# A change to a kernel

A Trainium2 kernel in raw Bass. Each change is traced through the code before it is run; then its result is given, and at the end why.

## The inputs

From the reference program:

~~~python
D_MODEL = 1024
BATCH = 1
SEQ = 512
DEPTH = 1
N_ATTN_HEADS = 8
ATTN_HEAD_DIM = 64
ATTN_WIDTH = N_ATTN_HEADS * ATTN_HEAD_DIM
Q_BLOCK = 128
FORGET_BIAS_OFFSET = 3.0
N_SGU_GROUPS = 8
SGU_GROUP_DIM = 64
SGU_WIDTH = N_SGU_GROUPS * SGU_GROUP_DIM
CHUNK = 128
N_BRANCHES = 2
D_FF = 2816
RMS_EPS = 1e-6
LN_EPS = 1e-5
IN_SIZES = (ATTN_WIDTH, ATTN_WIDTH, ATTN_WIDTH, N_ATTN_HEADS, SGU_WIDTH, SGU_WIDTH, N_BRANCHES * D_MODEL)
IN_WIDTH = sum(IN_SIZES)
SPLIT_POINTS = tuple(sum(IN_SIZES[:i + 1]) for i in range(len(IN_SIZES) - 1))
kernel_name = "macaron_fox_sgu_gated_hybrid"
_drawn_inputs = setup_inputs
def setup_inputs(seed: int = 0) -> dict:
    key = jax.random.key(seed)
    ks = jax.random.split(key, 20)
    f32 = jnp.float32
    def nrm(k, shape, scale):
        return jax.random.normal(k, shape, f32) * scale
    L = DEPTH
    return {
        "x": nrm(ks[0], (BATCH, SEQ, D_MODEL), 1.0),
        "ffn1_norm": 1.0 + nrm(ks[1], (L, D_MODEL), 0.05),
        "ffn1_w_in": nrm(ks[2], (L, D_MODEL, 2 * D_FF), D_MODEL ** -0.5),
        "ffn1_w_out": nrm(ks[3], (L, D_FF, D_MODEL), D_FF ** -0.5),
        "mix_norm": 1.0 + nrm(ks[4], (L, D_MODEL), 0.05),
        "w_in": nrm(ks[5], (L, D_MODEL, IN_WIDTH), D_MODEL ** -0.5),
        "b_forget": FORGET_BIAS_OFFSET + nrm(ks[6], (L, N_ATTN_HEADS), 0.1),
        "b_gate": nrm(ks[7], (L, N_BRANCHES * D_MODEL), 0.1),
        "sgu_ln_gain": 1.0 + nrm(ks[8], (L, SGU_WIDTH), 0.05),
        "sgu_ln_bias": nrm(ks[9], (L, SGU_WIDTH), 0.05),
        "sgu_w_spatial": nrm(ks[10], (L, N_SGU_GROUPS, CHUNK, CHUNK), CHUNK ** -0.5),
        "sgu_b_spatial": 1.0 + nrm(ks[11], (L, N_SGU_GROUPS, CHUNK), 0.1),
        "w_up_attn": nrm(ks[12], (L, ATTN_WIDTH, D_MODEL), ATTN_WIDTH ** -0.5),
        "w_up_sgu": nrm(ks[13], (L, SGU_WIDTH, D_MODEL), SGU_WIDTH ** -0.5),
        "w_out": nrm(ks[14], (L, D_MODEL, D_MODEL), D_MODEL ** -0.5),
        "ffn2_norm": 1.0 + nrm(ks[15], (L, D_MODEL), 0.05),
        "ffn2_w_in": nrm(ks[16], (L, D_MODEL, 2 * D_FF), D_MODEL ** -0.5),
        "ffn2_w_out": nrm(ks[17], (L, D_FF, D_MODEL), D_FF ** -0.5),
        "final_norm": 1.0 + nrm(ks[18], (D_MODEL,), 0.05),
    }
def setup_inputs(seed=0):
    import zlib
    import numpy as np
    out = dict(_drawn_inputs(seed))
    spreads = {}
    factors = {'b_forget': 53.872,
     'b_gate': 3.461,
     'sgu_ln_gain': 5.337,
     'sgu_ln_bias': 5.196,
     'ffn2_norm': 3.132}
    for name, (base, spread) in spreads.items():
        noise = np.random.default_rng([zlib.crc32(name.encode()), seed]).standard_normal(out[name].shape)
        drawn = base * np.exp(spread * noise) if base else spread * noise
        out[name] = __import__('jax').numpy.asarray(drawn.astype(out[name].dtype))
    for name, factor in factors.items():
        out[name] = (out[name] * factor).astype(out[name].dtype)
    return out
~~~

## The kernel

This version passes the check below. Parts that the changes do not touch are left out, as marked.

~~~python
from contextlib import ExitStack
import concourse.bass as bass
from concourse import mybir
F32 = mybir.dt.float32
F32R = mybir.dt.float32r
BF16 = mybir.dt.bfloat16
ACT = mybir.ActivationFunctionType
ALU = mybir.AluOpType
AXX = mybir.AxisListType.X
P = 128
D = 1024
T = 512
KD = D // P
TB = T // P
FF = 2816
NF = FF // P
HEADS, DH = 8, 64
AW = HEADS * DH
KA = AW // P
GROUPS, GC = 8, 64
SW = GROUPS * GC
NG = 2 * D // P
# ... lines 23 to 30 left out
RING = 4
FIN_IT = NF // 2
FIN_U, FIN_P = 4 * FIN_IT, 2 * FIN_IT
FOUT_U, FOUT_P = NF, NF // 2
FFN_U, FFN_P = FIN_U + FOUT_U, FIN_P + FOUT_P
MIX_U, MIX_P = 52, 26
U_MIX, P_MIX = FFN_U, FFN_P
U_FFN = [0, FFN_U + MIX_U]
P_FFN = [0, FFN_P + MIX_P]
R_Q, R_K, R_V, R_VG, R_U, R_G, R_UA, R_UG, R_O = 0, 4, 8, 12, 16, 20, 36, 40, 44
S_FFN1, S_MIX, S_FFN2, S_FINAL = range(4)
def build(nc, x, ffn1_norm, ffn1_w_in, ffn1_w_out, mix_norm, w_in, b_forget, b_gate, sgu_ln_gain, sgu_ln_bias,
# ... lines 43 to 51 left out
    with ctx:
# ... lines 53 to 55 left out
        def at(name, shape, dt, offset):
            return nc.alloc_sbuf_tensor_at(name, shape, dt, offset=offset)
# ... lines 58 to 65 left out
        xh = place("xh", [P, KD, T], F32R)
        xl = place("xl", [P, KD, T], F32R)
        raw = [place(f"raw{i}", [P, 2048]) for i in range(2)]
        wh = [place(f"wh{i}", [P, 1024], F32R) for i in range(RING)]
        wl = [place(f"wl{i}", [P, 1024], F32R) for i in range(RING)]
        work = [place(f"work{i}", [P, T]) for i in range(5)]
# ... lines 72 to 79 left out
        rows = place("rows", [48, P])
# ... lines 81 to 90 left out
        bforget = place("bforget", [HEADS, 1])
        lf_tok = place("lf_tok", [P, TB, HEADS])
        shared = used[0]
        kib = 1024
        act_h = at("act_h", [P, NF * T], F32R, shared)
        act_l = at("act_l", [P, NF * T], F32R, shared + NF * T * 4)
# ... lines 97 to 101 left out
        attn_h = at("attn_h", [P, KA, T], F32R, shared)
        attn_l = at("attn_l", [P, KA, T], F32R, shared + 16 * kib)
        v_tok = at("v_tok", [P, TB, AW], F32, shared + 32 * kib)
        vn = at("vn", [P, TB, SW], F32, shared + 40 * kib)
        sgu_l = at("sgu_l", [P, KA, T], F32R, shared + 40 * kib)
        uT = at("uT", [P, KA, T], F32, shared + 48 * kib)
        sgu_h = at("sgu_h", [P, KA, T], F32R, shared + 48 * kib)
        wsT = at("wsT", [P, GROUPS, P], F32, shared + 56 * kib)
        gates = at("gates", [P, NG, T], F32, shared + 60 * kib)
        g0 = shared + 60 * kib
        wsp = at("wsp", [P, GROUPS, P], F32, g0)
        lng = at("lng", [P, SW], F32, g0 + 4 * kib)
        lnb = at("lnb", [P, SW], F32, g0 + 6 * kib)
# ... lines 115 to 120 stand in the diff
        bank = [ctx.enter_context(nc.psum_tensor(f"bank{i}", [P, 512], F32)) for i in range(8)]
        def sem(name):
# ... lines 123 to 128 stand in the diff
        unit_used = sem("unit_used")
        block_ready = sem("block_ready")
        h_done = sem("h_done")
        xh_done = sem("xh_done")
        xl_done = sem("xl_done")
        sq_done = sem("sq_done")
        sqsum_done = sem("sqsum_done")
# ... lines 136 to 146 left out
        al_done = sem("al_done")
# ... lines 148 to 169 left out
        vg_evac = sem("vg_evac")
        vn_scaled = sem("vn_scaled")
        vn_done = sem("vn_done")
# ... lines 173 to 176 left out
        wsT_done = sem("wsT_done")
        mix_ready = sem("mix_ready")
        mix_evac = sem("mix_evac")
        sgu_prod = sem("sgu_prod")
        sgu_h_done = sem("sgu_h_done")
# ... lines 182 to 190 left out
        attn_done = sem("attn_done")
        gate_evac = sem("gate_evac")
        sig_done = sem("sig_done")
        upa_ready = sem("upa_ready")
        upa_evac = sem("upa_evac")
        upg_ready = sem("upg_ready")
        upg_evac = sem("upg_evac")
        m_done = sem("m_done")
        mh_done = sem("mh_done")
        ml_done = sem("ml_done")
# ... lines 201 to 218 left out
        def half_columns(slot, half):
            return raw[slot][:, :].rearrange("p (k n) -> p k n", k=KD)[:, :, half * P:(half + 1) * P]
# ... lines 221 to 224 left out
        def mixer_source(r):
            p = P_MIX + r // 2
            columns = r < R_V or R_U <= r < R_UA
            part = half_columns if columns else half_rows
# ... lines 229 to 231 left out
            return half_rows(p % 2, n % 2), p % 2, p // 2 + 1, False
        def ffn_in_source(e, c):
            p = P_FFN[e] + c % 2
# ... lines 235 to 241 stand in the diff
            part, buf, count, columns = source
            dve.wait_ge(hi_done, u + 1)
            hi = wh[slot][:, :].bitcast(F32)
            lo = wl[slot][:, :]
# ... lines 246 to 248 left out
            nc.vector.tensor_tensor(lo, part, hi, ALU.subtract).then_inc(lo_done, 1)
        def source_of(u):
            for e in range(2):
                n = u - U_FFN[e]
# ... lines 253 to 255 left out
                    return ffn_out_source(e, n - FIN_U)
            return mixer_source(u - U_MIX)
        def hi_unit(act, u):
# ... lines 259 to 265 stand in the diff
        N_ITEMS = len(ITEMS)
        block = ctx.enter_context(nc.Block())
        @block.sync
        def _(sp):
            for t in range(TB):
                sp.dma_start(x_in[:, t, :], x[0, t * P:(t + 1) * P, :]).then_inc(x_loaded[t], 16)
            def load(p, src, needs=None):
                if needs is not None:
# ... lines 274 to 284 stand in the diff
                w = ffn_w_out[e]
                u1, p1 = u0 + FIN_U, p0 + FIN_P
                load(p1, w[:, 0:2, :], u1 - 1)
                load(p1 + 1, w[:, 2:4, :], u1)
                with sp.Fori(1, FOUT_P // 2) as i:
# ... lines 290 to 296 stand in the diff
                     mix_w_in[:, 0:4, C_VG:C_VG + SW], mix_w_in[:, 4:8, C_VG:C_VG + SW],
                     cols(C_U, 256), cols(C_U + 256, 256)]
# ... lines 299 to 302 left out
            for n, src in enumerate(pairs):
                load(P_MIX + n, src, U_MIX + 2 * n - 2)
                if n == 9:
                    sp.wait_ge(c_done, 2)
                    sp.wait_ge(ones_rows, 2)
                    sp.wait_ge(qk_evac, 4)
# ... lines 309 to 315 stand in the diff
                sp.dma_start(out[0, t * P:(t + 1) * P, :], y_tok[:, t, :]).then_inc(stored, 16)
# ... lines 317 to 326 stand in the diff
            nc.gpsimd.memset(maskb[:, :], 0.0).then_inc(const_step, 1)
            pool.wait_ge(const_step, 4)
# ... lines 329 to 363 left out
            for t in range(TB):
                pool.wait_ge(vn_scaled, t + 1)
                nc.gpsimd.tensor_tensor(vtmp[t % 2][:, :], vn[:, t, :], lng[:, :], ALU.mult).then_inc(vn_mid, 1)
                pool.wait_ge(vn_mid, t + 1)
                nc.gpsimd.tensor_tensor(vn[:, t, :], vtmp[t % 2][:, :], lnb[:, :], ALU.add).then_inc(vn_done, 1)
            sum_squares(S_FFN2)
            sum_squares(S_FINAL)
        @block.scalar
        def _(act):
            step = [0]
            def link(ins):
# ... lines 375 to 389 stand in the diff
            def root(n):
                act.wait_ge(inv_done, n)
                nc.scalar.activation(ny[:, :], nt[:, :], ACT.Sqrt).then_inc(sqrt_done, 1)
            def ffn(e):
                s = 0 if e == 0 else 2
                u0 = U_FFN[e]
                hi_unit(act, u0 + 3)
                root(1 + s + (1 if e else 0))
# ... lines 398 to 406 stand in the diff
                        nc.scalar.activation(dst, work[2][:, :], ACT.Copy).then_inc(ah_done, 1)
                with act.Fori(0, FIN_IT - 1) as m:
                    def ahead(c):
                        source = ffn_in_source(e, c)
                        act.wait_ge(unit_used, m * 4 + used(u0 + c))
                        split_hi(act, source, (u0 + c) % RING, m + (source[2] + 1))
                    body(m, ahead)
                body(FIN_IT - 1, lambda c: hi_unit(act, u0 + FIN_U + c))
                u1 = u0 + FIN_U
                with act.Fori(1, FOUT_U // 4) as i:
                    for c in range(4):
                        source = ffn_out_source(e, c)
                        act.wait_ge(unit_used, i * 4 + used(u1 + c - RING))
# ... lines 420 to 433 stand in the diff
                hi_unit(act, U_MIX + r)
            act.wait_ge(f_logit, 1)
# ... lines 436 to 438 left out
            for r in range(8, 16):
                hi_unit(act, U_MIX + r)
            for t in range(TB):
                wait_unit(act, U_MIX + R_VG - 1)
# ... lines 443 to 447 left out
            for t in range(TB):
                wait_unit(act, U_MIX + R_U - 1)
                nc.scalar.activation(vn[:, t, :], bank[VG_BANK[t]][:, :], ACT.Gelu,
                                     scale=rtok[:, t:t + 1]).then_inc(vg_evac, 1)
            root(3)
            for r in range(20, 24):
                hi_unit(act, U_MIX + r)
# ... lines 455 to 463 stand in the diff
                if n >= 2:
                    act.wait_ge(pv_done, n - 1)
                nc.scalar.activation(work[2 + n % 2][:, 0:width], bank[6 + n % 2][:, 0:width],
                                     ACT.Copy).then_inc(pt_evac, 1)
            def attn_hi(b):
                act.wait_ge(pv_done, 8 * b + 8)
                nc.scalar.activation(attn_h[:, b, :], bank[b % 2][:, :], ACT.Copy).then_inc(attn_h_done, 1)
            for n in range(N_ITEMS):
                width = (ITEMS[n][1] + 1) * P
                act.wait_ge(max_done, n + 1)
                nc.scalar.activation(work[n % 2][:, 0:width], bank[4 + n % 2][:, 0:width], ACT.Exp,
                                     bias=negmax[:, n % 2:n % 2 + 1], scale=SCALE,
# ... lines 476 to 481 stand in the diff
                    hi_unit(act, U_MIX + R_G + 4 + n // 2)
            pt_copy(N_ITEMS - 1)
            attn_hi(KA - 1)
            for g in range(NG):
# ... lines 486 to 505 stand in the diff
            act.wait_ge(rtok_done, 5)
            for t in range(TB):
                act.wait_ge(yT_ready, TB + t + 1)
                nc.scalar.activation(y_tok[:, t, T:D], bank[4 + t][:, :], ACT.Copy,
                                     scale=rtok[:, t:t + 1]).then_inc(y1_evac, 1)
        @block.vector
        def _(dve):
            step = [0]
            def link(ins):
# ... lines 515 to 527 stand in the diff
                    else:
                        half = 1.0 if s == S_FFN2 else 0.5
                        nc.vector.scalar_tensor_tensor(h[:, d, :], bank[d][:, :], half, h[:, d, :],
                                                       op0=ALU.mult, op1=ALU.add).then_inc(h_done, 1)
                    if d >= 1 and s != S_FINAL:
                        lo(d - 1)
                if s != S_FINAL:
                    lo(KD - 1)
            def rsqrt_tail(n):
# ... lines 537 to 540 left out
                nc.vector.tensor_tensor(rtok[:, :] if n != 3 else nv[:, :], ny[:, :], nt[:, :],
                                        ALU.mult).then_inc(rtok_done, 1)
# ... lines 543 to 553 left out
            def ffn(e):
                s = 0 if e == 0 else 2
                u0 = U_FFN[e]
                lo_unit(dve, u0 + 3)
                token_rstd(s, 1 + s + (1 if e else 0))
                row_rstd(s)
                def body(m, ahead):
                    for jj in range(2):
                        n = (m * 2) + (NF * e + jj + 1)
                        dve.wait_ge(unit_used, m * 4 + used(u0 + 2 * jj + 1))
                        nc.vector.tensor_tensor(work[0][:, :], bank[2 * jj][:, :], rstd[:, :],
                                                ALU.mult).then_inc(g_scaled, 1)
                        nc.vector.tensor_tensor(work[1][:, :], bank[2 * jj + 1][:, :], rstd[:, :],
                                                ALU.mult).then_inc(u_scaled, 1)
                        ahead(2 * jj)
                        dve.wait_ge(u_scaled, n)
                        dve.wait_ge(silu_done, n)
                        nc.vector.tensor_tensor(work[2][:, :], work[0][:, :], work[1][:, :],
                                                ALU.mult).then_inc(a_done, 1)
                        ahead(2 * jj + 1)
                        dve.wait_ge(ah_done, n)
                        at_n = bass.ds(m * (2 * T) + jj * T, T)
                        nc.vector.tensor_tensor(act_l[:, at_n], work[2][:, :], act_h[:, at_n].bitcast(F32),
                                                ALU.subtract).then_inc(al_done, 1)
                with dve.Fori(0, FIN_IT - 1) as m:
                    body(m, lambda c: split_lo(dve, ffn_in_source(e, c), m * 4 + (u0 + 4 + c), (u0 + c) % RING))
                body(FIN_IT - 1, lambda c: lo_unit(dve, u0 + FIN_U + c))
                u1 = u0 + FIN_U
                with dve.Fori(1, FOUT_U // 4) as i:
                    for c in range(4):
                        split_lo(dve, ffn_out_source(e, c), i * 4 + (u1 + c), (u1 + c) % RING)
                for n in range(FOUT_U // 4 * 4, FOUT_U):
                    lo_unit(dve, u1 + n)
# ... lines 587 to 599 stand in the diff
                lo_unit(dve, U_MIX + r)
            row_rstd(S_MIX)
# ... lines 602 to 606 left out
            def evac_duo(n, dst):
                wait_unit(dve, U_MIX + 2 * n + 1)
                b0 = 2 * (n % 3)
                for a in range(2):
                    for half in range(2):
                        lanes = slice(half * DH, half * DH + DH)
                        last = nc.vector.tensor_tensor(dst[0:DH, 4 * (n % 2) + 2 * a + half, :],
# ... lines 614 to 651 left out
            for t in range(TB):
                nc.vector.tensor_scalar(vn[:, t, :], vn[:, t, :], lnmv[:, t, 0:1], nv[:, t:t + 1],
                                        ALU.subtract, ALU.mult).then_inc(vn_scaled, 1)
            for n in range(2):
                wait_unit(dve, U_MIX + R_U + 2 * n + 1)
                for a in range(2):
                    nc.vector.tensor_tensor(uT[:, 2 * n + a, :], bank[2 + 2 * n + a][:, :], rstd[:, :],
                                            ALU.mult).then_inc(u_evac, 1)
                if n == 0:
                    for half in range(2):
                        dve.wait_ge(wsT_ready, half + 1)
                        nc.vector.tensor_tensor(wsT[:, 4 * half:4 * half + 4, :],
                                                bank[half][:, :].rearrange("p (g t) -> p g t", g=4),
                                                tri[:, 0:P].unsqueeze(1).broadcast_to((P, 4, P)),
# ... lines 666 to 685 stand in the diff
                nc.vector.tensor_tensor(attn_l[:, b, :], bank[b % 2][:, :], attn_h[:, b, :].bitcast(F32),
                                        ALU.subtract).then_inc(attn_done, 1)
            for n in range(N_ITEMS):
# ... lines 689 to 692 left out
                nc.vector.tensor_scalar(negmax[:, i:i + 1], rowmax[:, i:i + 1], -SCALE, None,
                                        ALU.mult).then_inc(max_done, 1)
                if i == 0 and n >= 2:
                    g = n // 2 - 1
                    wait_unit(dve, U_MIX + R_G + g)
# ... lines 698 to 707 stand in the diff
            nc.vector.tensor_tensor(gates[:, NG - 1, :], bank[2 + (NG - 1) % 2][:, :], rstd[:, :],
# ... lines 709 to 726 stand in the diff
                                        ALU.subtract).then_inc(ml_done, 1)
            for d in range(KD):
                dve.wait_ge(upg_ready, d + 1)
# ... lines 730 to 748 stand in the diff
            dve.wait_ge(rtok_done, 5)
            for t in range(TB):
                dve.wait_ge(yT_ready, t + 1)
                nc.vector.tensor_scalar(y_tok[:, t, 0:T], bank[t][:, :], rtok[:, t:t + 1], None,
                                        ALU.mult).then_inc(y0_evac, 1)
        @block.tensor
        def _(pe):
            def three(dst, sh, sl, mh, ml, start, stop):
                nc.tensor.matmul(dst, sh, mh, start=start, stop=False)
                nc.tensor.matmul(dst, sh, ml, start=False, stop=False)
                return nc.tensor.matmul(dst, sl, mh, start=False, stop=stop)
            def duo(u, slot, banks, s=None, hooks=()):
                for k in range(KD):
                    if s is not None:
                        pe.wait_ge(xl_done, KD * s + k + 1)
                    for i in range(2):
                        if k == 0:
                            pe.wait_ge(lo_done, u + (i + 1))
                        w = (slot + i) % RING
                        last = three(bank[banks[i]][:, :], wh[w][:, k * P:(k + 1) * P], wl[w][:, k * P:(k + 1) * P],
                                     xh[:, k, :], xl[:, k, :], k == 0, k == KD - 1)
                        if k == KD - 1:
                            last.then_inc(unit_used, 1)
# ... lines 772 to 788 stand in the diff
                for t in range(TB):
                    last = nc.tensor.matmul(bank[7][:, t:t + 1], sqsum[:, t * P:(t + 1) * P], tri[:, P:P + 1],
                                            start=True, stop=True)
                last.then_inc(var_ready, 1)
            def spread(n):
                pe.wait_ge(rtok_done, n)
                for t in range(TB):
                    last = nc.tensor.matmul(bank[7][:, t * P:(t + 1) * P], rtok[:, t:t + 1].broadcast_to((P, P)),
                                            ident[:, :], start=True, stop=True)
                last.then_inc(rbc_ready, 1)
            def ffn(e):
                s = S_FFN1 if e == 0 else S_FFN2
                u0 = U_FFN[e]
                u1 = u0 + FIN_U
                pe.wait_ge(h_done, KD * s + 2)
                duo(u0, u0 % RING, (0, 1), s)
                pe.wait_ge(h_done, KD * s + 4)
                duo(u0 + 2, (u0 + 2) % RING, (2, 3), None,
                    ((0, lambda: variance(s)), (3, lambda: spread(1 if e == 0 else 4))))
                with pe.Fori(1, FIN_IT) as m:
# ... lines 809 to 818 stand in the diff
                    elif d == 2:
# ... lines 820 to 843 stand in the diff
            duo(U, U % RING, (0, 1), S_MIX)
            pe.wait_ge(h_done, KD * S_MIX + 4)
            duo(U + 2, (U + 2) % RING, (2, 3), None, ((0, lambda: variance(S_MIX)), (3, lambda: spread(2))))
            pe.wait_ge(wf_split, 1)
            for k in range(KD):
                nc.tensor.matmul(bank[6][:, :], wf_all[:, k, :], xh[:, k, :], start=(k == 0), stop=False)
                last = nc.tensor.matmul(bank[6][:, :], wf_all[:, k, :], xl[:, k, :], start=False, stop=(k == KD - 1))
            last.then_inc(f_ready, 1)
            duo(U + R_K, (U + R_K) % RING, (4, 5))
            def transpose_logf():
                pe.wait_ge(logf_done, 1)
                for t in range(TB):
                    last = nc.tensor.transpose(bank[6][:, t * HEADS:(t + 1) * HEADS], fz[0][:, t * P:(t + 1) * P],
# ... lines 857 to 892 left out
            def transpose_spatial():
                pe.wait_ge(small_loaded, 16 * (3 + GROUPS))
                pe.wait_ge(vg_evac, 2)
                for g in range(GROUPS):
                    last = nc.tensor.transpose(bank[g // 4][:, (g % 4) * P:(g % 4 + 1) * P], wsp[:, g, :],
                                               ident[:, :])
                    if g % 4 == 3:
                        last.then_inc(wsT_ready, 1)
            pe.wait_ge(v_evac, 2)
# ... lines 902 to 917 stand in the diff
                if n >= 2:
                    pe.wait_ge(exp_done, n - 1)
                dst = bank[4 + n % 2]
                nc.tensor.matmul(dst[:, 0:width], qa[0:DH + 2, hd, i * P:width], ka[0:DH + 2, hd, 0:width],
                                 start=True, stop=False)
                nc.tensor.matmul(dst[:, i * P:width], identb[:, :], maskb[:, :], start=False,
                                 stop=True).then_inc(s_ready, 1)
            def transposes(n):
# ... lines 926 to 928 left out
                for j in range(ITEMS[n][1] + 1):
                    last = nc.tensor.transpose(bank[6 + n % 2][:, j * P:(j + 1) * P],
                                               work[n % 2][:, j * P:(j + 1) * P], ident[:, :])
                last.then_inc(pt_ready, 1)
            def values(n):
# ... lines 934 to 939 left out
                for j in range(i + 1):
                    last = nc.tensor.matmul(bank[b % 2][half * DH:(half + 1) * DH, i * P:(i + 1) * P],
# ... lines 942 to 945 left out
            def gate_half(n):
# ... lines 947 to 949 left out
                if n % 2 == 0:
                    pe.wait_ge(lo_done, u + 1)
                    if g >= 2:
                        pe.wait_ge(gate_evac, g - 1)
                for k in range(n % 2 * 4, n % 2 * 4 + 4):
                    last = three(bank[2 + g % 2][:, :], wh[w][:, k * P:(k + 1) * P], wl[w][:, k * P:(k + 1) * P],
                                 xh[:, k, :], xl[:, k, :], k == 0, k == KD - 1)
                if n % 2 == 1:
                    last.then_inc(unit_used, 1)
            pe.wait_ge(qk_evac, 4)
# ... lines 960 to 967 stand in the diff
                if n >= 1:
                    transposes(n - 1)
                if n < N_ITEMS:
# ... lines 971 to 973 left out
            def upa_bank(d):
                if d in (2, 3):
                    pe.wait_ge(gate_evac, NG + d - 3)
                elif d in (4, 6):
# ... lines 978 to 1001 stand in the diff
                                           y_feat[:, d, t * P:(t + 1) * P], ident[:, :])
            pe.wait_ge(h_done, KD * S_FINAL + 4)
            for d in range(4):
                pe.wait_ge(y_done, d + 1)
                for t in range(TB):
                    last = back(0, t, d)
                    if d == 3:
                        last.then_inc(yT_ready, 1)
            pe.wait_ge(h_done, KD * S_FINAL + KD)
            for d in range(4, KD):
                pe.wait_ge(y_done, d + 1)
                for t in range(3):
                    last = back(1, t, d)
# ... lines 1015 to 1038 left out
~~~

## The check

Each version is built for the chip and then run in the instruction-level simulator with its race detector on. The run must end, and the outputs must be finite and agree with the reference within bounds. A version can fail by a data race, a semaphore race, a deadlock, NaN or inf, wrong values, a read of memory that it has not written, or a refusal by the build. The simulator fills memory that was never written with NaN and refuses most reads of bytes that still belong to an earlier tile.

## Change 1, to the kernel above

~~~diff
--- before.py
+++ after.py
@@ -115,6 +115,7 @@
         bsp = at("bsp", [P, KA, P], F32, g0 + 8 * kib)
         wf = at("wf", [P, KD, HEADS], F32, g0 + 10 * kib)
         wf_all = at("wf_all", [P, KD, P], F32R, g0 + 11 * kib)
+        sgu_p = at("sgu_p", [P, KA, T], F32, g0 + 11 * kib)
         fz = [at(f"fz{i}", [HEADS, T], F32, g0 + (15 + 2 * i) * kib) for i in range(6)]
         vtmp = [at(f"vtmp{i}", [P, T], F32, g0 + (27 + 2 * i) * kib) for i in range(2)]
         assert shared + 92 * kib <= nc.sbuf_usable_end, (shared + 92 * kib, nc.sbuf_usable_end)
@@ -123,6 +124,7 @@
             return ctx.enter_context(nc.semaphore(name))
         x_loaded = [sem(f"x_loaded{t}") for t in range(TB)]
         rows_loaded = sem("rows_loaded")
+        first_loaded = [sem(f"first_loaded{i}") for i in range(2)]
         raw_loaded = [sem(f"raw_loaded{i}") for i in range(2)]
         hi_done = sem("hi_done")
         lo_done = sem("lo_done")
@@ -235,7 +237,10 @@
             return half_columns(p % 2, c // 2), p % 2, p // 2 + 1, True
         def split_hi(act, source, slot, loads):
             part, buf, count, columns = source
-            act.wait_ge(raw_loaded[buf], loads * 16)
+            if isinstance(loads, int) and loads == 0:
+                act.wait_ge(first_loaded[buf], 16)
+            else:
+                act.wait_ge(raw_loaded[buf], loads * 16)
             dst = tiles(wh[slot]) if columns else wh[slot][:, :]
             nc.scalar.activation(dst, part, ACT.Copy).then_inc(hi_done, 1)
         def split_lo(dve, source, u, slot):
@@ -259,7 +264,7 @@
             source = source_of(u)
             if u >= RING:
                 wait_unit(act, u - RING)
-            split_hi(act, source, u % RING, source[2])
+            split_hi(act, source, u % RING, 0 if u < 2 else source[2])
         def lo_unit(dve, u):
             split_lo(dve, source_of(u), u, u % RING)
         ITEMS = [(hd, i) for hd in range(HEADS) for i in range(TB)]
@@ -274,11 +279,18 @@
                     sp.wait_ge(lo_done, needs)
                 dst = raw[p % 2][:, :].rearrange("p (k n) -> p k n", k=src.shape[1])
                 sp.dma_start(dst, src).then_inc(raw_loaded[p % 2], 16)
-            def ffn(e, needs0, needs1):
+            def ffn(e):
                 u0, p0 = U_FFN[e], P_FFN[e]
                 w = ffn_w_in[e]
-                load(p0, w[:, :, 0:256], needs0)
-                load(p0 + 1, w[:, :, FF:FF + 256], needs1)
+                if e == 0:
+                    for half in range(2):
+                        for i in range(2):
+                            c0 = i * FF + half * P
+                            sp.dma_start(half_columns(i, half), w[:, :, c0:c0 + P])\
+                                .then_inc(raw_loaded[i] if half else first_loaded[i], 16)
+                else:
+                    load(p0, w[:, :, 0:256], u0 - 2)
+                    load(p0 + 1, w[:, :, FF:FF + 256], u0)
                 with sp.Fori(1, FIN_IT) as m:
                     load(p0, w[:, :, bass.ds(m * 256, 256)], m * 4 + (u0 - 1))
                     load(p0 + 1, w[:, :, bass.ds(m * 256 + FF, 256)], m * 4 + u0)
@@ -290,7 +302,7 @@
                     load(p1, w[:, bass.ds(i * 4, 2), :], i * 4 + (u1 - 2))
                     load(p1 + 1, w[:, bass.ds(i * 4 + 2, 2), :], i * 4 + u1)
                 load(p1 + FOUT_P - 1, w[:, NF - 2:NF, :], u1 + NF - 4)
-            ffn(0, None, None)
+            ffn(0)
             cols = lambda c, n: mix_w_in[:, :, c:c + n]
             pairs = [cols(C_Q, 256), cols(C_Q + 256, 256), cols(C_K, 256), cols(C_K + 256, 256),
                      mix_w_in[:, 0:4, C_V:C_V + AW], mix_w_in[:, 4:8, C_V:C_V + AW],
@@ -309,7 +321,7 @@
                     for hd in range(HEADS):
                         sp.dma_start(qa[DH:DH + 1, hd, :], fz[4][hd:hd + 1, :]).then_inc(c_rows, 16)
                         sp.dma_start(ka[DH + 1:DH + 2, hd, :], fz[5][hd:hd + 1, :]).then_inc(c_rows, 16)
-            ffn(1, U_FFN[1] - 2, U_FFN[1])
+            ffn(1)
             for t in range(TB):
                 sp.wait_ge(y0_evac, t + 1)
                 sp.wait_ge(y1_evac, t + 1)
@@ -317,10 +329,6 @@
             sp.wait_ge(stored, 16 * TB)
         @block.gpsimd
         def _(pool):
-            for n, (v, k) in enumerate(((ffn1_norm[0], 8), (mix_norm[0], 8), (ffn2_norm[0], 8), (final_norm, 8),
-                                        (b_gate[0], 16))):
-                pool.dma_start(rows[8 * n:8 * n + k, :], v.rearrange("(k p) -> k p", p=P)).then_inc(rows_loaded, 16)
-            pool.dma_start(bforget[:, :], b_forget[0].rearrange("(h a) -> h a", a=1)).then_inc(rows_loaded, 16)
             nc.gpsimd.memset(ident[:, :], 0.0).then_inc(const_step, 1)
             nc.gpsimd.memset(identb[:, :], 0.0).then_inc(const_step, 1)
             nc.gpsimd.memset(tri[:, :], 1.0).then_inc(const_step, 1)
@@ -375,15 +383,17 @@
                 step[0] += 1
                 ins.then_inc(act_step, 1)
                 act.wait_ge(act_step, step[0])
-            def prepare(s):
+            def prepare(s, between=None):
                 for d in range(KD):
+                    if d == 2 and between is not None:
+                        between()
                     act.wait_ge(h_done, KD * s + d + 1)
                     gain = gains[:, KD * s + d:KD * s + d + 1]
                     dst = y_feat[:, d, :] if s == S_FINAL else xh[:, d, :]
                     done = y_done if s == S_FINAL else xh_done
                     nc.scalar.activation(dst, h[:, d, :], ACT.Copy, scale=gain).then_inc(done, 1)
                     if d >= 2:
-                        act.wait_ge(sqsum_done, (KD - 1) * s + d - 1)
+                        act.wait_ge(sqsum_done, (KD - 1) * s + max(1, d - 2))
                     elif s > 0:
                         act.wait_ge(sqsum_done, (KD - 1) * s)
                     nc.scalar.activation(squares[d % 2][:, :], h[:, d, :], ACT.Square).then_inc(sq_done, 1)
@@ -398,9 +408,9 @@
                 def body(m, ahead):
                     for jj in range(2):
                         n = (m * 2) + (NF * e + jj + 1)
-                        ahead(2 * jj)
                         act.wait_ge(g_scaled, n)
                         nc.scalar.activation(work[0][:, :], work[0][:, :], ACT.Silu).then_inc(silu_done, 1)
+                        ahead(2 * jj)
                         ahead(2 * jj + 1)
                         act.wait_ge(a_done, n)
                         dst = act_h[:, bass.ds(m * (2 * T) + jj * T, T)]
@@ -420,14 +430,18 @@
                         split_hi(act, source, (u1 + c) % RING, i + source[2])
                 for n in range(FOUT_U // 4 * 4, FOUT_U):
                     hi_unit(act, u1 + n)
+            for n, (v, k) in enumerate(((ffn1_norm[0], 8), (mix_norm[0], 8), (ffn2_norm[0], 8), (final_norm, 8),
+                                        (b_gate[0], 16))):
+                act.dma_start(rows[8 * n:8 * n + k, :], v.rearrange("(k p) -> k p", p=P)).then_inc(rows_loaded, 16)
+            act.dma_start(bforget[:, :], b_forget[0].rearrange("(h a) -> h a", a=1)).then_inc(rows_loaded, 16)
             act.wait_ge(gains_done, 1)
-            for u in range(3):
-                hi_unit(act, u)
-            prepare(S_FFN1)
+            prepare(S_FFN1, lambda: (hi_unit(act, 0), hi_unit(act, 1)))
+            hi_unit(act, 2)
             ffn(0)
-            for r in range(3):
+            for r in range(2):
                 hi_unit(act, U_MIX + r)
             prepare(S_MIX)
+            hi_unit(act, U_MIX + 2)
             hi_unit(act, U_MIX + 3)
             root(2)
             for r in range(4, 8):
@@ -455,9 +469,9 @@
             for b in range(KA):
                 act.wait_ge(u_evac, b + 1)
                 nc.scalar.activation(uT[:, b, :], uT[:, b, :], ACT.Gelu).then_inc(u_gelu, 1)
-            for b in range(KA):
+            def sgu_hi(b):
                 act.wait_ge(sgu_prod, b + 1)
-                nc.scalar.activation(sgu_h[:, b, :], work[b][:, :], ACT.Copy).then_inc(sgu_h_done, 1)
+                nc.scalar.activation(sgu_h[:, b, :], sgu_p[:, b, :], ACT.Copy).then_inc(sgu_h_done, 1)
             def pt_copy(n):
                 width = (ITEMS[n][1] + 1) * P
                 act.wait_ge(pt_ready, n + 1)
@@ -476,6 +490,8 @@
                                      accum_out=rowsum[:, n % 2:n % 2 + 1]).then_inc(exp_done, 1)
                 if n >= 1:
                     pt_copy(n - 1)
+                if 2 <= n < 2 + KA:
+                    sgu_hi(n - 2)
                 if n % 8 == 1 and n > 8:
                     attn_hi(n // 8 - 1)
                 if n % 2 == 1:
@@ -486,20 +502,19 @@
                 act.wait_ge(gate_evac, g + 1)
                 nc.scalar.activation(gates[:, g, :], gates[:, g, :], ACT.Sigmoid,
                                      bias=gains[:, 32 + g:33 + g]).then_inc(sig_done, 1)
-                if g % 4 == 3:
+                if g in (3, 7):
                     hi_unit(act, U_MIX + R_UG + g // 4)
-            for r in range(R_O, R_O + 3):
+            for r in range(R_UG + 2, R_O + 2):
                 hi_unit(act, U_MIX + r)
             for d in range(KD):
                 act.wait_ge(m_done, d + 1)
                 nc.scalar.activation(xh[:, d, :], gates[:, d, :], ACT.Copy).then_inc(mh_done, 1)
-                if d == 0:
-                    hi_unit(act, U_MIX + R_O + 3)
-                if d >= KD // 2:
-                    hi_unit(act, U_MIX + R_O + d)
-            for u in range(3):
+            for r in range(R_O + 2, MIX_U):
+                hi_unit(act, U_MIX + r)
+            for u in range(2):
                 hi_unit(act, U_FFN[1] + u)
             prepare(S_FFN2)
+            hi_unit(act, U_FFN[1] + 2)
             ffn(1)
             prepare(S_FINAL)
             root(5)
@@ -515,13 +530,15 @@
                 step[0] += 1
                 ins.then_inc(dve_step, 1)
                 dve.wait_ge(dve_step, step[0])
-            def prepare(s):
+            def prepare(s, between=None):
                 def lo(d):
                     dve.wait_ge(xh_done, KD * s + d + 1)
                     gain = gains[:, KD * s + d:KD * s + d + 1]
                     nc.vector.scalar_tensor_tensor(xl[:, d, :], h[:, d, :], gain, xh[:, d, :].bitcast(F32),
                                                    op0=ALU.mult, op1=ALU.subtract).then_inc(xl_done, 1)
                 for d in range(KD):
+                    if d == 2 and between is not None:
+                        between()
                     dve.wait_ge(block_ready, KD * s + d + 1)
                     if s == S_FFN1:
                         nc.vector.tensor_copy(h[:, d, :], bank[d][:, :]).then_inc(h_done, 1)
@@ -587,13 +604,13 @@
             dve.wait_ge(gains_ready, 1)
             nc.vector.tensor_copy(gains[:, :], bank[0][:, 0:48]).then_inc(gains_done, 1)
             dve.wait_ge(gains_done, 1)
-            for u in range(3):
-                lo_unit(dve, u)
-            prepare(S_FFN1)
+            prepare(S_FFN1, lambda: (lo_unit(dve, 0), lo_unit(dve, 1)))
+            lo_unit(dve, 2)
             ffn(0)
-            for r in range(3):
+            for r in range(2):
                 lo_unit(dve, U_MIX + r)
             prepare(S_MIX)
+            lo_unit(dve, U_MIX + 2)
             lo_unit(dve, U_MIX + 3)
             token_rstd(S_MIX, 2)
             for r in (4, 5):
@@ -666,20 +683,20 @@
                                                 ALU.mult).then_inc(wsT_done, 1)
                 for r in (20 + 2 * n, 21 + 2 * n):
                     lo_unit(dve, U_MIX + r)
-            MIX_BANK = (6, 7, 0, 1)
-            for b in range(KA):
+            def sgu_product(b):
                 dve.wait_ge(mix_ready, b + 1)
                 dve.wait_ge(small_loaded, 16 * (3 + GROUPS))
-                nc.vector.tensor_tensor(work[b][:, :].rearrange("p (n t) -> p n t", n=TB),
-                                        bank[MIX_BANK[b]][:, :].rearrange("p (n t) -> p n t", n=TB),
+                mixed = bank[(6, 7, 0, 1)[b]]
+                nc.vector.tensor_tensor(sgu_p[:, b, :].rearrange("p (n t) -> p n t", n=TB),
+                                        mixed[:, :].rearrange("p (n t) -> p n t", n=TB),
                                         bsp[:, b, :].unsqueeze(1).broadcast_to((P, TB, P)),
                                         ALU.add).then_inc(mix_evac, 1)
                 dve.wait_ge(mix_evac, b + 1)
                 dve.wait_ge(u_gelu, b + 1)
-                nc.vector.tensor_tensor(work[b][:, :], work[b][:, :], uT[:, b, :], ALU.mult).then_inc(sgu_prod, 1)
-            for b in range(KA):
+                nc.vector.tensor_tensor(sgu_p[:, b, :], sgu_p[:, b, :], uT[:, b, :], ALU.mult).then_inc(sgu_prod, 1)
+            def sgu_lo(b):
                 dve.wait_ge(sgu_h_done, b + 1)
-                nc.vector.tensor_tensor(sgu_l[:, b, :], work[b][:, :], sgu_h[:, b, :].bitcast(F32),
+                nc.vector.tensor_tensor(sgu_l[:, b, :], sgu_p[:, b, :], sgu_h[:, b, :].bitcast(F32),
                                         ALU.subtract).then_inc(sgu_done, 1)
             def attn_lo(b):
                 dve.wait_ge(attn_h_done, b + 1)
@@ -698,10 +715,15 @@
                     nc.vector.tensor_tensor(gates[:, g, :], bank[2 + g % 2][:, :], rstd[:, :],
                                             ALU.mult).then_inc(gate_evac, 1)
                     lo_unit(dve, U_MIX + R_G + 4 + g)
+                if n == 0:
+                    for b in range(KA):
+                        sgu_product(b)
                 dve.wait_ge(exp_done, n + 1)
                 link(nc.vector.reciprocal(rowinv[:, i:i + 1], rowsum[:, i:i + 1]))
                 nc.vector.tensor_scalar(work[i][:, 0:width], work[i][:, 0:width], rowinv[:, i:i + 1], None,
                                         ALU.mult).then_inc(p_done, 1)
+                if 3 <= n < 3 + KA:
+                    sgu_lo(n - 3)
                 if n % 8 == 2 and n > 8:
                     attn_lo(n // 8 - 1)
             wait_unit(dve, U_MIX + R_UA - 1)
@@ -709,18 +731,14 @@
                                     ALU.mult).then_inc(gate_evac, 1)
             lo_unit(dve, U_MIX + R_G + 4 + NG - 1)
             attn_lo(KA - 1)
-            for r in range(R_UG, R_UG + 4):
+            for r in (R_UG, R_UG + 1):
                 lo_unit(dve, U_MIX + r)
             for d in range(KD):
                 dve.wait_ge(upa_ready, d + 1)
                 dve.wait_ge(sig_done, d + 1)
                 nc.vector.tensor_tensor(gates[:, d, :], gates[:, d, :], bank[d][:, :], ALU.mult).then_inc(upa_evac, 1)
-            for r in range(R_O, R_O + 3):
+            for r in range(R_UG + 2, R_O + 2):
                 lo_unit(dve, U_MIX + r)
-            def merge(d):
-                dve.wait_ge(upg_evac, d + 1)
-                nc.vector.tensor_tensor(gates[:, d, :], gates[:, d, :], gates[:, KD + d, :],
-                                        ALU.add).then_inc(m_done, 1)
             def merged_lo(d):
                 dve.wait_ge(mh_done, d + 1)
                 nc.vector.tensor_tensor(xl[:, d, :], gates[:, d, :], xh[:, d, :].bitcast(F32),
@@ -730,19 +748,18 @@
                 dve.wait_ge(sig_done, KD + d + 1)
                 nc.vector.tensor_tensor(gates[:, KD + d, :], gates[:, KD + d, :], bank[d][:, :],
                                         ALU.mult).then_inc(upg_evac, 1)
-                if d == 0:
-                    merge(0)
-                if d == 1:
-                    merged_lo(0)
-            lo_unit(dve, U_MIX + R_O + 3)
-            for d in range(1, KD):
-                merge(d)
-                merged_lo(d)
-                if d >= KD // 2:
-                    lo_unit(dve, U_MIX + R_O + d)
-            for u in range(3):
+                dve.wait_ge(upg_evac, d + 1)
+                nc.vector.tensor_tensor(gates[:, d, :], gates[:, d, :], gates[:, KD + d, :],
+                                        ALU.add).then_inc(m_done, 1)
+                if d >= 1:
+                    merged_lo(d - 1)
+            merged_lo(KD - 1)
+            for r in range(R_O + 2, MIX_U):
+                lo_unit(dve, U_MIX + r)
+            for u in range(2):
                 lo_unit(dve, U_FFN[1] + u)
             prepare(S_FFN2)
+            lo_unit(dve, U_FFN[1] + 2)
             ffn(1)
             prepare(S_FINAL)
             token_rstd(S_FINAL, 5)
@@ -772,17 +789,25 @@
                     for at_k, hook in hooks:
                         if at_k == k:
                             hook()
-            def rows_unit(u, slot, mh, ml, start, stop, order=range(KD), before=None, signal=None):
+            def rows_unit(u, slot, mh, ml, start, order=range(KD), before=None):
                 pe.wait_ge(lo_done, u + 1)
                 for d in order:
                     if before is not None:
                         before(d)
                     last = three(bank[d][:, :], wh[slot][:, d * P:(d + 1) * P], wl[slot][:, d * P:(d + 1) * P],
-                                 mh, ml, start, stop)
-                    if signal is not None:
-                        last.then_inc(signal, 1)
-                if signal is None:
-                    last.then_inc(unit_used, 1)
+                                 mh, ml, start, False)
+                last.then_inc(unit_used, 1)
+            def last_rows(u, mh, ml, done):
+                pe.wait_ge(lo_done, u + 2)
+                for d in range(KD):
+                    for i in range(2):
+                        w = (u + i) % RING
+                        last = three(bank[d][:, :], wh[w][:, d * P:(d + 1) * P], wl[w][:, d * P:(d + 1) * P],
+                                     mh[i], ml[i], False, i == 1)
+                        if i == 1:
+                            last.then_inc(done, 1)
+                        elif d == KD - 1:
+                            last.then_inc(unit_used, 1)
             def variance(s):
                 pe.wait_ge(sqsum_done, (KD - 1) * (s + 1))
                 pe.wait_ge(h_done, KD * s + KD)
@@ -809,10 +834,10 @@
                     for jj in range(2):
                         pe.wait_ge(u_scaled, m * 2 + (NF * e + jj - 1))
                         duo(m * 4 + (u0 + 2 * jj), (u0 + 2 * jj) % RING, (2 * jj, 2 * jj + 1))
-                def unit(n, slot, order=range(KD), before=None, signal=None, start=False):
+                def unit(n, slot, start=False, order=range(KD), before=None):
                     pe.wait_ge(al_done, n + (NF * e + 1))
                     rows_unit(n + u1, slot, act_h[:, bass.ds(n * T, T)], act_l[:, bass.ds(n * T, T)],
-                              start, signal is not None, order, before, signal)
+                              start, order, before)
                 def bank_free(d):
                     if d == 0:
                         pe.wait_ge(u_scaled, NF * e + NF - 1)
@@ -820,24 +845,27 @@
                         pe.wait_ge(u_scaled, NF * e + NF)
                     elif d == 4:
                         pe.wait_ge(rstd_done, s + 1)
-                unit(0, u1 % RING, (4, 5, 6, 7, 0, 1, 2, 3), bank_free, start=True)
+                unit(0, u1 % RING, True, (4, 5, 6, 7, 0, 1, 2, 3), bank_free)
                 unit(1, (u1 + 1) % RING)
                 with pe.Fori(0, (NF - 6) // 4) as i:
                     for c in range(4):
                         unit(i * 4 + (2 + c), (u1 + 2 + c) % RING)
-                for n in range(NF - 4, NF):
-                    unit(n, (u1 + n) % RING, signal=block_ready if n == NF - 1 else None)
+                for n in range(NF - 4, NF - 2):
+                    unit(n, (u1 + n) % RING)
+                pe.wait_ge(al_done, NF * (e + 1))
+                parts = [[a[:, n * T:(n + 1) * T] for n in (NF - 2, NF - 1)] for a in (act_h, act_l)]
+                last_rows(u1 + NF - 2, *parts, block_ready)
             pe.wait_ge(rows_loaded, 16 * 6)
             pe.wait_ge(const_step, 8)
             nc.tensor.transpose(bank[0][:, 0:48], rows[:, :], ident[0:48, 0:48]).then_inc(gains_ready, 1)
             pe.wait_ge(gains_done, 1)
-            for d in range(KD):
-                for t in range(TB):
-                    if d == 0:
-                        pe.wait_ge(x_loaded[t], 16)
+            for t in range(TB):
+                pe.wait_ge(x_loaded[t], 16)
+                for d in range(KD):
                     last = nc.tensor.transpose(bank[d][:, t * P:(t + 1) * P], x_in[:, t, d * P:(d + 1) * P],
                                                ident[:, :])
-                last.then_inc(block_ready, 1)
+                    if t == TB - 1:
+                        last.then_inc(block_ready, 1)
             ffn(0)
             U = U_MIX
             pe.wait_ge(h_done, KD * S_MIX + 2)
@@ -902,16 +930,6 @@
             duo(U + R_U, (U + R_U) % RING, (2, 3), None, ((5, transpose_spatial),))
             pe.wait_ge(v_evac, 4)
             duo(U + R_U + 2, (U + R_U + 2) % RING, (4, 5))
-            pe.wait_ge(vn_done, TB)
-            pe.wait_ge(wsT_done, 2)
-            pe.wait_ge(vg_evac, 4)
-            for b, bk in enumerate((6, 7, 0, 1)):
-                for n in range(TB):
-                    for half in range(2):
-                        g = 2 * b + half
-                        last = nc.tensor.matmul(bank[bk][half * GC:(half + 1) * GC, n * P:(n + 1) * P],
-                                                vn[:, n, g * GC:(g + 1) * GC], wsT[:, g, :], start=True, stop=True)
-                last.then_inc(mix_ready, 1)
             def scores(n):
                 hd, i = ITEMS[n]
                 width = (i + 1) * P
@@ -960,8 +978,19 @@
             pe.wait_ge(c_rows, 16 * 2 * HEADS)
             pe.wait_ge(v_evac, 4)
             pe.wait_ge(u_evac, 4)
+            scores(0)
+            pe.wait_ge(vn_done, TB)
+            pe.wait_ge(wsT_done, 2)
+            pe.wait_ge(vg_evac, 4)
+            for b, bk in enumerate((6, 7, 0, 1)):
+                for n in range(TB):
+                    for half in range(2):
+                        g = 2 * b + half
+                        last = nc.tensor.matmul(bank[bk][half * GC:(half + 1) * GC, n * P:(n + 1) * P],
+                                                vn[:, n, g * GC:(g + 1) * GC], wsT[:, g, :], start=True, stop=True)
+                last.then_inc(mix_ready, 1)
             for n in range(N_ITEMS + 1):
-                if n < N_ITEMS:
+                if 0 < n < N_ITEMS:
                     scores(n)
                 if n == 1:
                     pe.wait_ge(mix_evac, 4)
@@ -978,24 +1007,22 @@
                     pe.wait_ge((exp_done, pt_evac)[(d - 4) // 2], N_ITEMS)
                 elif d < 2:
                     pe.wait_ge(attn_done, 3 + d)
-            for k in range(KA):
-                u = U + R_UA + k
-                pe.wait_ge(attn_done, k + 1)
-                rows_unit(u, u % RING, attn_h[:, k, :], attn_l[:, k, :], k == 0, k == KA - 1,
-                          (2, 3, 4, 5, 6, 7, 0, 1) if k == 0 else range(KD), upa_bank if k == 0 else None,
-                          upa_ready if k == KA - 1 else None)
+            def up(r, moving_h, moving_l, before, order, done):
+                for k in range(KA - 2):
+                    rows_unit(U + r + k, (U + r + k) % RING, moving_h[:, k, :], moving_l[:, k, :], k == 0,
+                              order if k == 0 else range(KD), before if k == 0 else None)
+                last_rows(U + r + KA - 2, *([a[:, k, :] for k in (KA - 2, KA - 1)] for a in (moving_h, moving_l)),
+                          done)
+            pe.wait_ge(attn_done, 2)
+            up(R_UA, attn_h, attn_l, upa_bank, (2, 3, 4, 5, 6, 7, 0, 1), upa_ready)
             pe.wait_ge(sgu_done, KA)
-            for k in range(KA):
-                u = U + R_UG + k
-                rows_unit(u, u % RING, sgu_h[:, k, :], sgu_l[:, k, :], k == 0, k == KA - 1, range(KD),
-                          (lambda d: pe.wait_ge(upa_evac, d + 1)) if k == 0 else None,
-                          upg_ready if k == KA - 1 else None)
-            for k in range(KD):
-                u = U + R_O + k
+            up(R_UG, sgu_h, sgu_l, lambda d: pe.wait_ge(upa_evac, d + 1), range(KD), upg_ready)
+            for k in range(KD - 2):
                 pe.wait_ge(ml_done, k + 1)
-                rows_unit(u, u % RING, xh[:, k, :], xl[:, k, :], k == 0, k == KD - 1, range(KD),
-                          (lambda d: pe.wait_ge(upg_evac, d + 1)) if k == 0 else None,
-                          block_ready if k == KD - 1 else None)
+                rows_unit(U + R_O + k, (U + R_O + k) % RING, xh[:, k, :], xl[:, k, :], k == 0, range(KD),
+                          (lambda d: pe.wait_ge(upg_evac, d + 1)) if k == 0 else None)
+            pe.wait_ge(ml_done, KD)
+            last_rows(U + R_O + KD - 2, *([a[:, k, :] for k in (KD - 2, KD - 1)] for a in (xh, xl)), block_ready)
             ffn(1)
             def back(half, t, d):
                 return nc.tensor.transpose(bank[4 * half + t][:, (d % 4) * P:(d % 4 + 1) * P],
~~~

### Trace

1. The diff, hunk by hunk.
 - `sgu_p`: 8 KiB at g0+11 KiB, over `wf_all`, `fz[0]`, `fz[1]` and later `gates[5..9]`.
 - `first_loaded[2]`: new semaphores. `split_hi`/`hi_unit` use them for units 0 and 1.
 - SP `ffn(0)`: four half-column DMAs into `raw[0..1]`. `ffn(1)` keeps its waits.
 - Pool's six small DMAs move to ACT (`rows_loaded`).
 - ACT/DVE `prepare`: `between` hook, looser `sqsum_done` wait.
 - ACT `body`: Silu before the first `ahead`.
 - Third units of FFN1, mixer and FFN2 now follow `prepare`.
 - SGU products move into attention items, through `sgu_p`; the mix matmuls follow `scores(0)`.
 - Up and output projections: units 42 to 51 are split in another order. `merge` is inlined.
 - PE: `last_rows` takes the last two units bank by bank, for FFN out, both up projections and `R_O`. Input transposes go t-outer.

2. First loads. Units 0 and 1 read half 0 of raw0 and raw1 after `first_loaded[buf]` 16. Units 2 and 3 have count p//2+1 = 1, so they wait for `raw_loaded[buf]` 16, which the half-1 DMA gives. Each semaphore has one DMA in flight for that value. The m=1 load waits for `lo_done` 3, which covers units 0 and 2 of raw0. Later counts keep one increment of 16 per pair. In the loops `loads` is a register expression or above 0. Closed.

3. Small DMAs. PE waits for `rows_loaded` 96 = 6·16, the total, before it reads `rows`. All six are issued on ACT before `gains_done` is waited for, so no cycle arises.

4. Start-up order. ACT at d=0,1 needs `h_done` 1,2, and DVE gives both before its own hook. The hook's `lo_unit(0)` waits for `hi_done` 1, and ACT's hook at d=2 supplies it. `block_ready` now rises at t=3 for d=0..7, after each bank's four transposes. No cycle.

5. Does `max(1, d - 2)` free `squares[d%2]` too early? The Pool sum's lines are left out. From the count of 7 per stage, the first sum takes squares 0 and 1, and sum j takes square j. Then d=2 and d=3 need count 1, d=4 needs 2 and d=7 needs 5. The new expression gives exactly these.

6. ACT `body`. Silu n needs `g_scaled` n, which DVE issues after `unit_used`. DVE then waits for `hi_done` for `ahead(2*jj)`, which ACT gives after Silu without waiting for `a_done`. No cycle on the first, middle or last trip.

7. SGU in attention. DVE at n=0 posts `max_done` 1, then waits for `mix_ready` 1..4. PE issues the mix after `scores(0)` (bank 4) with nothing from DVE beyond earlier work. Banks 6,7,0,1 are read before `mix_evac` 4, and PE waits for that at n=1 before `transposes(0)` into bank 6. ACT runs `sgu_hi` at n=2..5 and DVE `sgu_lo` at n=3..6. `gates[5]`, the first gate slot over `sgu_p`, is evacuated later: g = n//2-1 gives n=12. `sgu_h[b]` overwrites `uT[b]` after `sgu_prod` b+1; `sgu_l` overwrites `vn` after all four `mix_ready`. The `wf_all` reads precede the mix on PE. The last readers of `fz[1]` are in lines left out; PE's `c_rows` wait precedes `scores(0)` and the mix. No fault is shown.

8. Up projections. Bank 1 in `upa_bank` waits for `attn_done` 4, so `last_rows` for k=2,3 is covered. hi 40 waits for unit 36 and hi 41 for unit 37. hi 42 waits for 38, which posts `unit_used` at d=7, and hi 43 for unit 39's completion. hi 44 and 45 need 40 and 41, whose banks need `upa_evac`, given by DVE before lo 42. The order ends without a cycle. Units 46 to 51 likewise wait for 42 to 47.

9. `last_rows` releases bank d while banks d+1..7 are still to come. Which moving operands do those later banks read, and who overwrites them?
 - FFN out: the operands are `act_h`/`act_l` blocks 20 and 21. The following `prepare` writes `xh`, `xl`, `h`. Closed.
 - Up: `attn_*` and `sgu_*` are not rewritten by the upa/upg consumers. `xh` is written after `m_done`, and its last gate readers come earlier on PE. Closed.
 - Output: `last_rows(U + R_O + KD - 2, *([a[:, k, :] for k in (KD - 2, KD - 1)] for a in (xh, xl)), block_ready)`. Every bank d reads `xh[:,6,:]` (i=0) and `xh[:,7,:]` (i=1).

10. ACT after the output units. It issues hi for U_FFN[1]+0 and +1, which wait for units 48 and 49, both finished before `last_rows`. Then `prepare(S_FFN2)`, s=2, writes `xh[:, d, :]` after `act.wait_ge(h_done, KD * s + d + 1)`. DVE posts that after `block_ready` 16+d+1.
 - d=0: write of `xh[0]` after bank 0. Later banks do not read it.
 - d=3: the same for `xh[3]`.
 - d=6: ACT waits for `h_done` 23, from `block_ready` 23, posted by bank 6's last matmul. PE still has bank 7, whose i=0 matmuls `three(bank[7], wh, wl, xh[6], xl[6])` read `xh[:,6,:]`. ACT writes `xh[:,6,:]` with no wait on them.
 - d=7: `block_ready` 24 follows every read of `xh[7]`.

11. Does another wait order d=6? The `sqsum_done` waits at d≤5 depend on squares from h blocks up to 3, not on bank 7. The unit 50 `unit_used` increment follows exactly the bank 7, i=0 reads. The old code met it in `hi_unit(U_FFN[1] + 2)` ahead of `prepare`; that call now comes after. In the old PE order `xh[6]` was also read wholly before unit 51 began. DVE's path to `h_done` 23 holds `lo(0..4)` and `block_ready` 23 only. The suspicion stands.

12. `xl[:,6,:]`: DVE's `lo(6)` runs in trip d=7, after `block_ready` 24, so only `xh[6]` is exposed. PSUM is clean, since each bank is read after its stop matmul.

13. Weighing. The loads, counts, SGU move and slot reuse close, and no cycle was found. What remains is the ACT write of `xh[:,6,:]` in `prepare(S_FFN2)` against PE's bank 7 reads of the same bytes. The engines run independently, as the Trainium skill's architecture overview says, with order only through semaphores; none links these two. The missing order exists on every schedule, so the race detector should report it even if the reads happen to finish first. The forecast is a data race.

Verdict before the run: it fails with a data race (chance of passing: 7 in 100).

### Result

The version failed with a data race.

~~~text
RaceCondition: Single-core race (core 0)
WRITE(xh_50) without proper synchronization with prior op READ(xh_50) which is PE instruction #3166, but this WRITE is only synchronized with PE instructions through #3163.
Prior Instruction I-4730 :  PE Matmult out=[dt.float32@bank7_set:[[512, 128], [1, 512]]] in=[dt.float32r@xh_50_set+3072:[[4096, 128], [1, 512]], dt.float32r@wl0_58_set+896:[[1024, 128], [1, 128]]] start_tensor_calc=False stop_tensor_calc=False tile_size=(128, 128) tile_position=(0, 0)  update:S[unit_used]++1
Current Instruction I-1107 : ACT Activation wait:S[h_done]>=23 out=[dt.float32r@xh_50_set+3072:[[4096, 128], [1, 512]]] in=[dt.float32@h_49_set+3072:[[4096, 128], [1, 512]], 0, dt.float32@gains_73_set+22:[[48, 128], [1, 1]], 0] func=ActivationFunctionType.Copy  update:S[xh_done]++1
~~~

## Trying a fix

Steps 10 and 11 found it: ACT's WRITE of `xh` at +3072, block 6, waits only for `h_done` 23, which covers PE through #3163. READ #3166 is bank 7's last i=0 matmul and increments `unit_used`. Waiting there for unit 50 keeps the third `hi_unit` after `prepare`.

~~~diff
--- before.py
+++ after.py
@@ -389,4 +389,6 @@
                         between()
                     act.wait_ge(h_done, KD * s + d + 1)
+                    if s == S_FFN2 and d == KD - 2:
+                        wait_unit(act, U_MIX + MIX_U - 2)
                     gain = gains[:, KD * s + d:KD * s + d + 1]
                     dst = y_feat[:, d, :] if s == S_FINAL else xh[:, d, :]
~~~

Unit 50's increment sits on the last read of `xh[:, 6, :]`, so the write now follows it. PE issues that matmul after waits on `lo_done` and `ml_done` already met, so no cycle arises; the later `hi_unit(act, U_FFN[1] + 2)` waits for the same unit. Block 7 is covered by `block_ready` 24. The remaining risk is `prepare(S_FINAL)`: the place of `y_feat` is left out, and if it overlaps `act_h` or `act_l` block 20, another race would show. Chance of passing: 89 in 100.

The patched version passed the check.

The run confirms that ACT's order on unit 50 removes the reported race and that no second fault fails the check; that includes the doubt over `y_feat`; the patched version was not run on a chip. The patch cures the fault. `wait_unit` is defined in left-out lines. Given up is only the overlap of ACT's block 6 copy and later work with bank 7's i=0 reads; the late third `hi_unit` stays.

## Why change 1 failed

The deciding rule comes from the message, and the Trainium skill's architecture page calls unsynchronised access to one memory a real hazard: a signal for one bank says nothing of operands that later banks still read. Before the change, unit `R_O + 6` was finished on all banks before the last unit posted anything, and `hi_unit(act, U_FFN[1] + 2)` before `prepare` also waited for that unit. A chip has no order here either; whether values are spoiled depends on timing, not run.

The trace in hindsight. The forecast was right. Step 10 decided it, with step 11 ruling out the other waits and step 12 rightly clearing `xl[:, 6, :]`. One sentence of step 9 is false for the second FFN: after `ffn(1)` comes `prepare(S_FINAL)`, in which ACT writes `y_feat` and DVE writes `h`, while neither writes `xh` or `xl`. Where `y_feat` lies is not printed, so step 9 could not close that case; the patched version keeps it unchanged and passed. Recounted: `h_done` 23, `block_ready` 24, units 48 and 49 for the two early hi units, and the third sum of the stage (`sqsum_done` 7·2+3 = 17) at d=5 all hold. Steps 5 and 7 lean on left-out lines: the Pool sums and the last readers of `fz[1]`. The patched version keeps both pieces of code unchanged, so its pass settles them for the simulator, together with the load, deadlock and slot doubts. The trace named no second fault, and none showed.

To carry over. When two accumulation steps are interleaved bank by bank with a signal per bank, check for each signal which moving operands the later banks still read and who overwrites them. When a weight-split call is moved, check whether its slot wait also protected those operands.
